# A change to a kernel

A Trainium2 kernel in Tile. Each change is traced through the code before it is run; then its result is given, and at the end why.

## The inputs

From the reference program:

~~~python
D_MODEL = 1024
BATCH = 1
SEQ = 512
DEPTH = 2
GRID_W = 64
CTX_LEN = 256
MLA_HEADS = 4
MLA_Q_RANK = 256
MLA_KV_RANK = 128
MLA_NOPE = 128
MLA_ROPE = 64
MLA_V = 128
MLA_SCALE = (MLA_NOPE + MLA_ROPE) ** -0.5
Q_BLOCK = 128
ROPE_BASE = 10000.0
ML_HEADS = 4
ML_DH = 64
ML_W = ML_HEADS * ML_DH
ML_CHUNK = 128
LRU_W = 256
LRU_BLOCKS = 4
LRU_BD = LRU_W // LRU_BLOCKS
CONV_W = 4
CONV_LEFT = 2
LRU_C = 8.0
D_FF = 4 * D_MODEL
EPS = 1e-6
MLA_IN = MLA_Q_RANK + MLA_KV_RANK + MLA_ROPE
ML_IN = 4 * ML_W + 4 * ML_HEADS
LRU_IN = 2 * LRU_W
D_IN = MLA_IN + ML_IN + LRU_IN
MIX_W = MLA_HEADS * MLA_V + ML_W + LRU_W
kernel_name = "hymba_style_mla_mlstm_rglru_diffusion_trunk"
_drawn_inputs = setup_inputs
def setup_inputs(seed: int = 0) -> dict:
    key = jax.random.key(seed)
    ks = jax.random.split(key, 24)
    L = DEPTH
    nrm = lambda k, shape, s: jax.random.normal(k, shape, jnp.float32) * s
    gk = jax.random.split(ks[11], 4)
    f_bias = jnp.linspace(3.0, 6.0, ML_HEADS, dtype=jnp.float32)
    ml_gate_bias = jnp.concatenate([
        nrm(gk[0], (L, ML_HEADS), 0.1),
        f_bias + nrm(gk[1], (L, ML_HEADS), 0.1),
        nrm(gk[2], (L, ML_HEADS), 0.1),
        f_bias + nrm(gk[3], (L, ML_HEADS), 0.1)], axis=-1)
    a0 = jax.random.uniform(ks[18], (L, 2, LRU_W), jnp.float32, minval=0.9, maxval=0.999)
    return {
        "x": nrm(ks[0], (BATCH, SEQ, D_MODEL), 1.0),
        "c": nrm(ks[1], (BATCH, D_MODEL), 1.0),
        "ctx": nrm(ks[2], (BATCH, CTX_LEN, D_MODEL), 1.0),
        "c_ctx": nrm(ks[3], (D_MODEL,), 1.0),
        "w_mod": nrm(ks[4], (L, D_MODEL, 6 * D_MODEL), 0.5 * D_MODEL ** -0.5),
        "b_mod": nrm(ks[5], (L, 6 * D_MODEL), 0.02),
        "w_in": nrm(ks[6], (L, D_MODEL, D_IN), D_MODEL ** -0.5),
        "mla_g_q": 1.0 + nrm(ks[7], (L, MLA_Q_RANK), 0.1),
        "mla_w_uq": nrm(ks[8], (L, MLA_Q_RANK, MLA_HEADS * (MLA_NOPE + MLA_ROPE)), MLA_Q_RANK ** -0.5),
        "mla_g_kv": 1.0 + nrm(ks[9], (L, MLA_KV_RANK), 0.1),
        "mla_w_ukv": nrm(ks[10], (L, MLA_KV_RANK, MLA_HEADS * (MLA_NOPE + MLA_V)), MLA_KV_RANK ** -0.5),
        "ml_gate_bias": ml_gate_bias,
        "lru_conv_w": nrm(ks[12], (L, CONV_W, LRU_W), CONV_W ** -0.5),
        "lru_conv_b": nrm(ks[13], (L, LRU_W), 0.02),
        "lru_w_a": nrm(ks[14], (L, 2, LRU_BLOCKS, LRU_BD, LRU_BD), LRU_BD ** -0.5),
        "lru_b_a": nrm(ks[15], (L, 2, LRU_W), 0.02),
        "lru_w_x": nrm(ks[16], (L, 2, LRU_BLOCKS, LRU_BD, LRU_BD), LRU_BD ** -0.5),
        "lru_b_x": nrm(ks[17], (L, 2, LRU_W), 0.02),
        "lru_lam": jnp.log(a0) - jnp.log1p(-a0),
        "w_out": nrm(ks[19], (L, MIX_W, D_MODEL), MIX_W ** -0.5),
        "w_ff1": nrm(ks[20], (L, D_MODEL, D_FF), D_MODEL ** -0.5),
        "w_ff2": nrm(ks[21], (L, D_FF, D_MODEL), D_FF ** -0.5),
        "final_g": 1.0 + nrm(ks[22], (D_MODEL,), 0.1),
    }
def setup_inputs(seed=0):
    import zlib
    import numpy as np
    out = dict(_drawn_inputs(seed))
    spreads = {}
    factors = {'mla_g_q': 8.0, 'mla_g_kv': 6.301, 'lru_conv_b': 4.437, 'lru_b_a': 31.519, 'lru_b_x': 8.0}
    for name, (base, spread) in spreads.items():
        noise = np.random.default_rng([zlib.crc32(name.encode()), seed]).standard_normal(out[name].shape)
        drawn = base * np.exp(spread * noise) if base else spread * noise
        out[name] = __import__('jax').numpy.asarray(drawn.astype(out[name].dtype))
    for name, factor in factors.items():
        out[name] = (out[name] * factor).astype(out[name].dtype)
    return out
~~~

## The kernel

This version passes the check below. Parts that the changes do not touch are left out, as marked.

~~~python
from contextlib import ExitStack
import numpy as np
import concourse.bass as bass
import concourse.tile as tile
from concourse import mybir
from concourse._compat import with_exitstack
F32 = mybir.dt.float32
F32R = mybir.dt.float32r
I32 = mybir.dt.int32
AF = mybir.ActivationFunctionType
OP = mybir.AluOpType
AX = mybir.AxisListType
PSUM = bass.MemoryType.PSUM
L = 2
D = 1024
NK = 8
SEQ = 512
CTX = 256
T = CTX + SEQ
NB = T // 128
NF = 32
FB = 4
NMR = 5
PACE = {"gates": (1.0, 0.79), "lru": (0.93, 0.86), "mod": (1.89, 0.0), "ml": (0.93, 1.21), "tail": (1.5, 1.5),
        "ybc": (3.0, 1.94), "att": (1.0, 0.85), "dot5": (6.0, 0.0), "dot": (7.44, 0.0), "steps": (1.2, 1.2), "pairs": (1.0, 1.0)}
MB = 1
EPS = 1e-6
H = 4
NOPE = 128
ROPE = 64
VD = 128
QR = 256
KVR = 128
SCALE = (NOPE + ROPE) ** -0.5
DH = 64
GRID_W = 64
NEG = -1e30
COL_CONVW, COL_CONVB, COL_BA, COL_BX = 0, 8, 10, 14
COL_GQ, COL_GKV, COL_GB, COL_BMOD = 18, 20, 21, 22
NCOL_L = 70
COL_FG = L * NCOL_L
COL_C = COL_FG + 8
NCOLS = COL_C + 16
CST_ID, CST_COS, CST_SIN, CST_MASK = 0, 128, 128 + SEQ, 128 + 2 * SEQ
NCST = 1408
BOTH = [(0, CTX), (CTX, T)]
LAT = [(CTX, T)]
HALVES = [(CTX, CTX + SEQ // 2), (CTX + SEQ // 2, T)]
PO = 1024 - T
@with_exitstack
def trunk_kernel(ctx, tc, ins, out, dbg=None):
    nc = tc.nc
    dma = nc.sync.dma_start
    act = nc.scalar.activation
    V = nc.vector
    mm = nc.tensor.matmul
    const = ctx.enter_context(tc.tile_pool(name="const", bufs=1))
    wp = ctx.enter_context(tc.tile_pool(name="wp", bufs=3))
    sl = ctx.enter_context(tc.tile_pool(name="sl", bufs=1))
    sp = ctx.enter_context(tc.tile_pool(name="sp", bufs=2))
    pp = ctx.enter_context(tc.tile_pool(name="pp", bufs=1, space=PSUM))
    dp = ctx.enter_context(tc.tile_pool(name="dp", bufs=1, space=bass.MemoryType.DRAM))
    gdma = nc.gpsimd.dma_start
    SLOTS = {"u": 16, "z": 16, "lx": 4, "ls": 4, "aw": 3}
    SB = 3120
    def slot(tag, name, dt=F32, shape=None):
        return view(sl.tile([128, SB // 4], dt, tag=tag, bufs=SLOTS[tag], name=name), shape)
    def view(t, shape):
        if shape is None:
            return t[:, :T]
        n = int(np.prod(shape))
        names = "abcd"[:len(shape)]
        return t[:, :n].rearrange(f"p ({' '.join(names)}) -> p {' '.join(names)}",
                                  **{c: v for c, v in zip(names[1:], shape[1:])})
    def ps2(name="p2"):
        return pp.tile([128, 1024], F32, tag="p2", bufs=3, name=name)
    def ps1(name="p1"):
        return pp.tile([128, 512], F32, tag="p1", bufs=2, name=name)
    def dump(key, ap):
        if dbg is not None and key in dbg:
            dma(dbg[key], ap)
    ident = const.tile([128, 128], F32, name="ident")
    dma(ident, ins["cst"][:, CST_ID:CST_ID + 128])
    cols = const.tile([128, NCOLS], F32, name="cols")
    dma(cols, ins["cols"])
    x = [const.tile([128, T], F32, name=f"x{k}") for k in range(NK)]
    cst = const.tile([128, NCST - 128], F32, name="cst")
    cosT, sinT = cst[:, 0:SEQ], cst[:, SEQ:2 * SEQ]
    mask = cst[:, 2 * SEQ:2 * SEQ + 256].rearrange("p (d t) -> p d t", d=2)
    lams = const.tile([128, L, 4], F32, name="lams")
    ones = const.tile([128, 1], F32, name="ones")
    nc.any.memset(ones, 1.0)
    nhalf = const.tile([128, 24], F32, name="nhalf")
    nc.any.memset(nhalf, -0.5)
    fold = const.tile([128, 2], F32, name="fold")
    V.reduce_sum(fold, ident.rearrange("p (j r) -> p r j", j=4)[:, 0:2], axis=AX.X)
    def col(l, c):
        return cols[:, l * NCOL_L + c:l * NCOL_L + c + 1]
    def run(g):
        for _ in g:
            pass
    def chain(*gens):
        for g in gens:
            yield from g
    def until(cond):
        while not cond():
            yield 0.3
    def slow(g, f):
        for c in g:
            yield f * c
    def weave(*gens):
        at = [[0.0, i, g] for i, g in enumerate(gens)]
        while any(e[2] is not filler for e in at):
            e = min(at)
            c = next(e[2], None)
            if c is None:
                at.remove(e)
            else:
                e[0] += c
                yield c
    def split_raw(src, shape, eng=None):
        raw = wp.tile(shape, F32, tag="raw", bufs=3, name="raw")
        dma(raw, src)
        hi = wp.tile(shape, F32R, tag="whi", name="whi")
        lo = wp.tile(shape, F32R, tag="wlo", name="wlo")
        nc.scalar.copy(hi, raw)
        (eng or V).tensor_tensor(lo, raw, hi.bitcast(F32), op=OP.subtract)
        return hi, lo
    def split_act(src, a, b, tag, name, shape=None, tag2=None):
        hi = slot(tag, name + "h", F32R, shape)
        lo = slot(tag2 or tag, name + "l", F32R, shape)
        h, w = (hi[:, a:b], lo[:, a:b]) if shape is None else (hi, lo)
        nc.scalar.copy(h, src)
        V.tensor_tensor(w, src, h.bitcast(F32), op=OP.subtract)
        return hi, lo
    PASSES = ((0, 0), (0, 1), (1, 0))
    def mm3(dst, w, r, first, last):
        for i, (a, b) in enumerate(PASSES):
            mm(dst, w[a], r[b], start=first and i == 0, stop=last and i == 2)
    def dense(ps, wk, rk, segs, M=128, po=PO):
        n = len(wk)
        for k in range(n):
            for i, (a, b) in enumerate(PASSES):
                for t0, t1 in segs:
                    mm(ps[:M, po + t0:po + t1], wk[k][a], rk[k][b][:, t0:t1],
                       start=(k == 0 and i == 0), stop=(k == n - 1 and i == 2))
            yield 1e-3 * (segs[-1][1] - segs[0][0]) * 1.3
    def rsqrt(v, n):
        y = sp.tile([128, 24], F32, tag="rsq", bufs=2, name="rsq")[:, :n]
        nc.gpsimd.tensor_tensor(y, v, nhalf[:, :n], op=OP.pow)
        return y
    class Norm:
        def __init__(self, segs, n, name):
            self.segs, self.n, self.name = segs, n, name
            self.acc = None
        def add(self, c, segs=None):
            a, e = (segs or self.segs)[0][0], (segs or self.segs)[-1][1]
            if self.acc is None:
                self.acc, self.has = slot("z", self.name + "acc"), set()
            if a not in self.has:
                self.has.add(a)
                act(self.acc[:, a:e], c[:, a:e], AF.Square)
            else:
                sq = slot("aw", self.name + "sq")
                act(sq[:, a:e], c[:, a:e], AF.Square)
                V.tensor_tensor(self.acc[:, a:e], self.acc[:, a:e], sq[:, a:e], op=OP.add)
        def columns(self, seg, out=None):
            a, e = seg
            nb = (e - a) // 128
            ps = ps1("nps")
            for i in range(nb):
                mm(ps[:, i:i + 1], self.acc[:, a + 128 * i:a + 128 * i + 128], ones, start=True, stop=True)
            v = sp.tile([128, 24], F32, tag="rsv", bufs=2, name="rsv")
            V.tensor_scalar(v[:, :nb], ps[:, :nb], 1.0 / self.n, EPS, op0=OP.mult, op1=OP.add)
            return ps, rsqrt(v[:, :nb], nb)
        def spread(self, seg, ps, y):
            for i in range((seg[1] - seg[0]) // 128):
                mm(ps[:, 128 * i:128 * i + 128], y[:, i:i + 1].to_broadcast([128, 128]), ident, start=True, stop=True)
            return ps[:, :seg[1] - seg[0]]
        def rinv(self, seg):
            return self.spread(seg, *self.columns(seg))
    cs = const.tile([128, NK, 32], F32, name="cs")
    nc.gpsimd.memset(cs, 0.0)
    act(cs[:, :, 0:2], cols[:, COL_C:COL_C + 16].rearrange("p (k r) -> p k r", r=2), AF.Silu)
    modv = [const.tile([128, 6, NK, 2], F32, name=f"mod{l}") for l in range(L)]
    def mod_vec(l, v, pace):
        ps = ps1("modp")
        for k in range(NK):
            w = wp.tile([128, D], F32, tag="raw", bufs=3, name="modw")
            dma(w, ins["w_mod"][k * 128:(k + 1) * 128, v * D:(v + 1) * D])
            for j in range(4):
                mm(ps[32 * j:32 * j + 32, :256], cs[:, k, :], w[:, 256 * j:256 * j + 256],
                   start=(k == 0), stop=(k == NK - 1))
            if k < NK - 1:
                yield pace
        st = sp.tile([128, 256], F32, tag="vw", bufs=2, name="modst")
        V.tensor_copy(st, ps[:, :256])
        pt = ps1("modt")
        for hh in range(2):
            nc.tensor.transpose(pt[:, 128 * hh:128 * hh + 128], st[:, 128 * hh:128 * hh + 128], ident)
        b0 = l * NCOL_L + COL_BMOD + v * NK
        for hh in range(2):
            o = modv[l][:, v].rearrange("p (j e) r -> p e j r", e=2)[:, hh]
            i0 = pt[:, 128 * hh:128 * hh + 128].rearrange("p (j r) -> p j r", j=4)[:, :, 0:2]
            i1 = cols[:, b0:b0 + NK].rearrange("p (j e) -> p e j", e=2)[:, hh].unsqueeze(2).to_broadcast([128, 4, 2])
            V.tensor_tensor(o, i0, i1, op=OP.add)
        if v in (1, 4):
            V.tensor_scalar(modv[l][:, v], modv[l][:, v], 1.0, None, op0=OP.add)
        yield pace
    def mod_rows(rows):
        for r in range(2):
            for i in range(2):
                rows.append(slot("z", "cb", shape=[512]))
        rows.append(slot("z", "modjunk", shape=[512]))
        for r in range(2):
            for i in range(2):
                dma(rows[4], ins["crow"][r:r + 1, 512 * i:512 * i + 512].to_broadcast([128, 512]))
                act(rows[2 * r + i], rows[4], AF.Silu)
                yield 1.0
    def mod_dot(l, v, pace, rows):
        junk = rows[4]
        acc = sp.tile([128, NK, 2, 2], F32, tag="modacc", bufs=1, name="modacc")
        for m in range(NK):
            w = wp.tile([128, D], F32, tag="raw", bufs=3, name="modw")
            dma(w, ins["w_modT"][6 * l + v - NMR, m])
            for r in range(2):
                for i in range(2):
                    V.scalar_tensor_tensor(junk, w[:, 512 * i:512 * i + 512], 1.0, rows[2 * r + i], op0=OP.mult, op1=OP.mult,
                                           accum_out=acc[:, m, i, r:r + 1])
            yield pace
        o = modv[l][:, v]
        V.tensor_tensor(o, acc[:, :, 0], acc[:, :, 1], op=OP.add)
        b0 = l * NCOL_L + COL_BMOD + v * NK
        V.tensor_tensor(o, o, cols[:, b0:b0 + NK].unsqueeze(2).to_broadcast([128, NK, 2]), op=OP.add)
        if v in (1, 4):
            V.tensor_scalar(o, o, 1.0, None, op0=OP.add)
        yield pace
    def mod_load(j, tags):
        ws = []
        for k in range(NK):
            ws.append(slot(next(tags), "modw", shape=[2, 256]))
            dma(ws[k], ins["w_mod"][128 * k:128 * k + 128].rearrange("p (v c) -> p v c", c=D)[:, 0:2, 256 * j:256 * j + 256])
        return ws
    def mod_block(j, ws):
        ps = ps1("modp")
        for k in range(NK):
            mm(ps[32 * (k % 4):32 * (k % 4) + 32], cs[:, k, :], ws[k], start=(k < 4), stop=(k >= 4))
        st = sp.tile([128, 2, 2, 128], F32, tag="nd", bufs=2, name="modst")
        V.tensor_copy(st, ps.rearrange("p (v h c) -> p v h c", v=2, h=2))
        pt = ps1("modt")
        for v in range(2):
            for h in range(2):
                o = 4 * v + 2 * h
                mm(pt[:, o:o + 2], st[:, v, h], fold, start=True, stop=True)
        b = cols[:, COL_BMOD:COL_BMOD + 2 * NK].rearrange("p (v m) -> p v m", v=2)[:, :, 2 * j:2 * j + 2]
        o = modv[0][:, 0:2, 2 * j:2 * j + 2]
        V.tensor_tensor(o, pt[:, 0:8].rearrange("p (v h r) -> p v h r", v=2, r=2),
                        b.unsqueeze(3).to_broadcast([128, 2, 2, 2]), op=OP.add)
        V.tensor_scalar(o[:, 1], o[:, 1], 1.0, None, op0=OP.add)
    def cond(seg):
        return 1 if seg[0] == 0 else 0
    def new_u():
        return [(slot("u", "uh", F32R), slot("u", "ul", F32R)) for _ in range(NK)]
    def modulate(l, v, s, rinv, chunks, u):
        r, Q = cond(s), slice(*s)
        for k in chunks:
            xn = slot("aw", "xn")
            scale, shift = [modv[l][:, v + i, k, r:r + 1] for i in (1, 0)]
            V.scalar_tensor_tensor(xn[:, Q], x[k][:, Q], scale, rinv, op0=OP.mult, op1=OP.mult)
            hi, lo = u[k]
            act(hi[:, Q], xn[:, Q], AF.Identity, bias=shift)
            V.scalar_tensor_tensor(lo[:, Q], xn[:, Q], shift, hi[:, Q].bitcast(F32), op0=OP.add, op1=OP.subtract)
    class Modulated:
        EARLY = 6
        def __init__(self, l, v, segs, norm):
            self.l, self.v, self.segs, self.norm = l, v, segs, norm
        def early(self):
            s = self.segs[0]
            self.u, self.rinv = new_u(), self.norm.rinv(s)
            yield
            for k in range(0, self.EARLY, 2):
                modulate(self.l, self.v, s, self.rinv, (k, k + 1), self.u)
                yield
        def finish(self, first):
            s, e = self.segs
            modulate(self.l, self.v, s, self.rinv, range(self.EARLY, NK), self.u)
            for k in range(NK // 2):
                first.step(s, k)
            y = self.norm.columns(e)
            for k in range(NK // 2, NK):
                first.step(s, k)
            rinv = self.norm.spread(e, *y)
            for k in range(NK):
                modulate(self.l, self.v, e, rinv, (k,), self.u)
                first.step(e, k)
                yield 2e-3 * (e[1] - e[0])
    class Output:
        def __init__(self, segs, norm):
            self.segs, self.norm = segs, norm
        def span(self, s):
            rinv = self.norm.rinv(s)
            for k in range(NK):
                if k % 2 == 0:
                    yield
                o = slot("u", "o")
                V.scalar_tensor_tensor(o[:, s[0]:s[1]], x[k][:, s[0]:s[1]], cols[:, COL_FG + k:COL_FG + k + 1],
                                       rinv, op0=OP.mult, op1=OP.mult)
                (dma, nc.scalar.dma_start)[k % 2](out[:, k, s[0] - CTX:s[1] - CTX], o[:, s[0]:s[1]])
        def early(self):
            yield from self.span(self.segs[0])
        def finish(self):
            run(self.span(self.segs[1]))
    def gated_add(l, v, m, ps, segs, po=PO):
        for s in segs:
            r = cond(s)
            V.scalar_tensor_tensor(x[m][:, s[0]:s[1]], ps[:, po + s[0]:po + s[1]],
                                   modv[l][:, v, m, r:r + 1], x[m][:, s[0]:s[1]],
                                   op0=OP.mult, op1=OP.add)
    def wchunks(hl):
        return [(hl[0][:, k], hl[1][:, k]) for k in range(NK)]
    def out_proj(l, y, sweeps, norm, after):
        early = after.early()
        for i, segs in enumerate(sweeps):
            for mp in range(NK // 2):
                w = split_raw(ins["w_outc"][l, 0, mp], [128, 2, 4, 128])
                for mi in range(2):
                    m = 2 * mp + mi
                    ps = ps2("outp")
                    yield from dense(ps, [(w[0][:, mi, j], w[1][:, mi, j]) for j in range(4)], y, segs)
                    gated_add(l, 2, m, ps, segs)
                    if i and mp:
                        next(early, None)
                    norm.add(x[m], segs)
    class First:
        def __init__(self, wks, rk, Ms):
            self.wks, self.rk, self.Ms = wks, rk, Ms
            self.ps = [ps2("first") for _ in wks]
        def step(self, s, k):
            for ps, wk, M in zip(self.ps, self.wks, self.Ms):
                for i, (a, b) in enumerate(PASSES):
                    mm(ps[:M, PO + s[0]:PO + s[1]], wk[k][a][:, :M], self.rk[k][b][:, s[0]:s[1]],
                       start=(k == 0 and i == 0), stop=(k == NK - 1 and i == 2))
    def in_chunk(l, u, c, segs, got, M=128):
        w = wchunks(split_raw(ins["w_inc"][l, c], [128, NK, 128]))
        ps = ps2("inp")
        yield from dense(ps, [(a[:, :M], b[:, :M]) for a, b in w], u, segs, M)
        got(ps)
    def in_gates(l, u, z):
        z["kg"] = slot("z", "kg")
        z["spare"] = [slot("lx", "xp", shape=[SB // 4]) for _ in range(2)]
        z["xb"] = [t[:, :T + 6] for t in z["spare"]]
        for xp in z["xb"]:
            nc.any.memset(xp[:, 0:2], 0.0)
            nc.any.memset(xp[:, CTX + 2:CTX + 5], 0.0)
            nc.any.memset(xp[:, T + 5:T + 6], 0.0)
        if l:
            w = [wchunks(split_raw(ins["w_inc"][l, c], [128, NK, 128])) for c in range(3)]
        else:
            raw, hi, lo = [[wp.tile([128, NK, 128], dt, tag=t, bufs=3, name=t) for _ in range(3)]
                           for t, dt in (("raw", F32), ("whi", F32R), ("wlo", F32R))]
            def load(j):
                for c in range(3):
                    dma(raw[c][:, 2 * j:2 * j + 2], ins["w_inc"][l, c, :, 2 * j:2 * j + 2])
            def split(j):
                for c in range(3):
                    r, h, o = [t[c][:, 2 * j:2 * j + 2] for t in (raw, hi, lo)]
                    nc.scalar.copy(h, r)
                    nc.gpsimd.tensor_tensor(o, r, h.bitcast(F32), op=OP.subtract)
            z["load"], z["split"] = load, split
            w = [wchunks(t) for t in zip(hi, lo)]
        first = First(w, u, [80, 128, 128])
        yield first
        act(z["kg"][:80], first.ps[0][:80, PO:], AF.Identity, bias=col(l, COL_GB)[:80])
        for xp, ps in zip(z["xb"], first.ps[1:]):
            nc.scalar.copy(xp[:, 2:2 + CTX], ps[:, PO:PO + CTX])
            nc.scalar.copy(xp[:, CTX + 5:T + 5], ps[:, PO + CTX:])
    def in_kvq(l, u, z, t0):
        z["kt"] = [slot("z", "kt", shape=[NB, 128]) for _ in range(2)]
        z["vt"] = [slot("z", "vt", shape=[NB, 2, DH + 1]) for _ in range(2)]
        for t in z["vt"]:
            nc.any.memset(t[:, :, :, DH:DH + 1], 1.0)
        for half in range(2):
            ws = [split_raw(ins["w_inkv"][l, half, i], [128, 4, 256]) for i in range(2)]
            for b in range(NB):
                ps = ps2("kvp")
                for k in range(NK):
                    w = ws[k // 4]
                    bs = slice(128 * b, 128 * b + 128)
                    mm3(ps[:, :256], (u[k][0][:, bs], u[k][1][:, bs]),
                        (w[0][:, k % 4], w[1][:, k % 4]), k == 0, k == NK - 1)
                    if k % 2:
                        yield 0.66
                for p in range(2):
                    pv = ps[:, 128 * p:128 * p + 128]
                    if half == 0:
                        nc.scalar.copy(z["kt"][p][:, b], pv)
                    else:
                        nc.scalar.copy(z["vt"][p][:, b, :, 0:DH], pv.rearrange("p (h d) -> p h d", h=2))
        z["q"] = [slot("z", "mlq") for _ in range(2)]
        for c in range(2):
            yield from in_chunk(l, u, 3 + c, BOTH if t0 == 0 else LAT,
                                lambda ps: act(z["q"][c][:, t0:], ps[:, PO + t0:], AF.Copy, scale=DH ** -0.5))
    def in_mla(l, u, z, t0):
        lat = BOTH if t0 == 0 else LAT
        z["ckv"] = slot("z", "ckv")
        def got_kv(ps):
            nc.scalar.copy(z["ckv"], ps[:, PO:])
            norm = Norm(BOTH, KVR, "ckvn")
            norm.add(z["ckv"])
            for s in BOTH:
                V.scalar_tensor_tensor(z["ckv"][:, s[0]:s[1]], z["ckv"][:, s[0]:s[1]], col(l, COL_GKV), norm.rinv(s),
                                       op0=OP.mult, op1=OP.mult)
        yield from in_chunk(l, u, 9, BOTH, got_kv)
        norm = Norm(lat, QR, "cqn")
        z["cq"] = []
        for c in range(2):
            def got(ps):
                norm.add(ps[:, PO:])
                g = col(l, COL_GQ + c)
                hi, lo = slot("z", "cqh", F32R), slot("z", "cql", F32R)
                act(hi[:, t0:], ps[:, PO + t0:], AF.Copy, scale=g)
                V.scalar_tensor_tensor(lo[:, t0:], ps[:, PO + t0:], g, hi[:, t0:].bitcast(F32),
                                       op0=OP.mult, op1=OP.subtract)
                z["cq"].append((hi, lo))
            yield from in_chunk(l, u, 10 + c, lat, got)
        qs = sp.tile([128, 2, NB], F32, tag="qsc", bufs=1, name="qsc")
        for s in lat:
            b = slice(s[0] // 128, s[1] // 128)
            _, y = norm.columns(s)
            V.tensor_scalar(qs[:, 0, b], y, SCALE, None, op0=OP.mult)
            V.tensor_scalar(qs[:, 1, b], y, -SCALE, None, op0=OP.mult)
        z["qsc"] = qs
        yield 0.5
    def in_outgates(l, u, z, t0):
        mla_keys(l, z)
        z["o"], z["gates"] = [slot("z", "o") for _ in range(2)], 0
        lat = BOTH if t0 == 0 else LAT
        for c in range(2):
            yield from in_chunk(l, u, 7 + c, lat,
                                lambda ps: act(z["o"][c][:, t0:], ps[:, PO + t0:], AF.Tanh, scale=0.5))
            z["gates"] += 1
        for c in range(2):
            def got(ps):
                g = slot("aw", "gelu")
                act(g[:, t0:], ps[:, PO + t0:], AF.Gelu_apprx_tanh)
                V.tensor_tensor(z["gb"][c][:, t0:], z["gb"][c][:, t0:], g[:, t0:], op=OP.mult)
                dump(f"yC{c}.{l}", z["gb"][c])
            yield from in_chunk(l, u, 5 + c, lat, got)
    def lru(l, z, t0):
        wl = wp.tile([128, 2, 2, 2, 128], F32, tag="raw", bufs=3, name="lruw")
        dma(wl, ins["w_lru"][l])
        lam = lams[:, l]
        t = sp.tile([128, 6, 4], F32, tag="lrus", bufs=1, name="lrus")
        V.tensor_scalar(t[:, 0], lam, -1.0, None, op0=OP.mult)
        V.tensor_tensor(t[:, 1], t[:, 0], lam, op=OP.max)
        act(t[:, 1], t[:, 1], AF.Exp, scale=-1.0)
        V.tensor_scalar(t[:, 2], t[:, 1], 2.0, None, op0=OP.add)
        V.reciprocal(t[:, 2], t[:, 2])
        V.tensor_tensor(t[:, 2], t[:, 1], t[:, 2], op=OP.mult)
        V.tensor_tensor(t[:, 3], t[:, 2], t[:, 2], op=OP.mult)
        V.memset(t[:, 4], 1.0 / 17.0)
        for n in (15, 13, 11, 9, 7, 5, 3, 1):
            V.tensor_tensor(t[:, 4], t[:, 4], t[:, 3], op=OP.mult)
            V.tensor_scalar(t[:, 4], t[:, 4], 1.0 / n, None, op0=OP.add)
        V.tensor_tensor(t[:, 4], t[:, 4], t[:, 2], op=OP.mult)
        V.tensor_scalar(t[:, 4], t[:, 4], 2.0, None, op0=OP.mult)
        V.scalar_tensor_tensor(t[:, 4], t[:, 0], 0.0, t[:, 4], op0=OP.max, op1=OP.add)
        V.tensor_scalar(t[:, 5], t[:, 4], -4.0, None, op0=OP.mult)
        hb = sp.tile([128, 8], F32, tag="lrub", bufs=1, name="lrub")
        V.tensor_scalar(hb, cols[:, l * NCOL_L + COL_BA:l * NCOL_L + COL_BA + 8], 0.5, None, op0=OP.mult)
        yield 1.0
        z["gb"] = [slot("z", "gb") for _ in range(2)]
        for c in range(2):
            xp = z["xb"][c]
            xst = slot("lx", "xs", shape=[SB // 4])
            z["spare"].append(xst)
            xs = xst[:, :T]
            w = [col(l, COL_CONVW + 4 * c + j) for j in range(4)]
            for a, b, off in ((0, CTX, 0), (CTX, T, 3)):
                V.tensor_scalar(xs[:, a:b], xp[:, a + off:b + off], w[0], col(l, COL_CONVB + c),
                                op0=OP.mult, op1=OP.add)
                for j in range(1, 4):
                    V.scalar_tensor_tensor(xs[:, a:b], xp[:, a + off + j:b + off + j], w[j], xs[:, a:b],
                                           op0=OP.mult, op1=OP.add)
                    yield 0.4
            sg, sp_ = {}, {}
            for d in range(2):
                for g in range(2):
                    ps = ps2("lrup")
                    for a, b in BOTH:
                        mm(ps[:, PO + a:PO + b], wl[:, g, d, c], xs[:, a:b], start=True, stop=True)
                    st = slot("ls", "sig", shape=[SB // 4])
                    if c == 1:
                        sp_[d, g] = st
                    s = st[:, :T]
                    act(s, ps[:, PO:], AF.Tanh, scale=0.5, bias=hb[:, 4 * g + 2 * d + c:4 * g + 2 * d + c + 1])
                    sg[d, g] = s
                    yield 1.3
            z["spare"] += [sp_[k] for k in ((0, 1), (1, 1), (0, 0), (1, 0)) if k in sp_]
            av, wv = [], []
            for d in range(2):
                cz = t[:, 5, 2 * d + c:2 * d + c + 1]
                r, i = sg[d, 0], sg[d, 1]
                a = slot("aw", "lru_a")
                act(a, r, AF.Exp, scale=cz, bias=cz)
                act(r, r, AF.Tanh, scale=cz, bias=cz)
                V.scalar_tensor_tensor(i, i, 1.0, xs, op0=OP.add, op1=OP.mult)
# ... lines 508 to 518 left out
            for d in range(2):
# ... lines 520 to 523 left out
                else:
                    for s0, s1, ini in ((0, CTX, 0.0), (CTX, T, h[:, 0:1])):
                        V.tensor_tensor_scan(h[:, s0:s1][:, ::-1], a[:, s0:s1][:, ::-1], i[:, s0:s1][:, ::-1],
                                             initial=ini, op0=OP.mult, op1=OP.add)
# ... lines 528 to 531 left out
    R = 36
    def ml_gates(l, z):
        kg = z["kg"]
        def row(tag, name, init=False):
            t = slot(tag, name)[:R]
            if init:
                nc.any.memset(t, 0.0)
            return t
# ... lines 540 to 548 left out
        V.scalar_tensor_tensor(lf, fg, 0.0, lf, op0=OP.min, op1=OP.subtract)
# ... lines 550 to 556 left out
        V.tensor_tensor_scan(m[0:4], lf[0:4], ig[0:4], initial=0.0, op0=OP.add, op1=OP.max)
        for s0, s1, ini in ((0, CTX, 0.0), (CTX, T, m[32:36, 0:1])):
            V.tensor_tensor_scan(m[32:36, s0:s1][:, ::-1], lf[32:36, s0:s1][:, ::-1], ig[32:36, s0:s1][:, ::-1],
                                 initial=ini, op0=OP.add, op1=OP.max)
# ... lines 561 to 571 left out
        V.tensor_tensor(r, bb, m, op=OP.subtract)
# ... lines 573 to 583 left out
        P = slice(0, 4)
        V.tensor_copy(w2[P, 0:128], r[P, 0:128])
        V.tensor_tensor(c3(w2[P, 128:]), c3(r[P, 128:]), bc(m[P, 127:T - 1:128], NB - 1), op=OP.add)
        P = slice(32, 36)
# ... lines 588 to 603 left out
        wold = sp.tile([128, 2, 2, NB], F32, tag="wold", bufs=1, name="wold")
# ... lines 605 to 614 left out
        rd = dp.tile([2, 4, T], F32, name=f"r{l}")
# ... lines 616 to 619 left out
    def mlstm(l, z, t0):
        b0 = t0 // 128
        r, colt, wold = z["r"], z["colt"], z["wold"]
        def ccol(i, off, d, h, b):
            c = off + 32 * d + h
            return colt[i][:, b, c:c + 1]
# ... lines 626 to 635 left out
        C = [view(t, [NB, 2, DH + 1]) for t in z["spare"][4:6]]
# ... lines 637 to 639 left out
        for i in range(NB - 1):
            for d in range(2):
                b, nb = order[d][i], order[d][i + 1]
                vw = sp.tile([128, H, DH + 1], F32, tag="vw", bufs=2, name="vw")
# ... lines 644 to 664 left out
        B = slice(b0, NB)
        sT, nd = {}, {}
        def weights(h, d, w):
            w["w"] = wT = slot("aw", "wT")
            gdma(wT[:, t0:], r[d, h:h + 1, t0:].to_broadcast([128, T - t0]))
            for b in range(b0, NB):
                V.scalar_tensor_tensor(wT[:, 128 * b:128 * b + 128], wT[:, 128 * b:128 * b + 128], ccol(0, 0, d, h, b),
                                       mask[:, d], op0=OP.add, op1=OP.add)
            act(wT[:, t0:], wT[:, t0:], AF.Exp)
        def scores(h):
            p, hp = h // 2, slice(64 * (h % 2), 64 * (h % 2) + 64)
            sT[h] = ps2("sT")
            for b in range(b0, NB):
                bs = slice(128 * b, 128 * b + 128)
                mm(sT[h][:, PO + 128 * b:PO + 128 * b + 128], kT[p][hp, bs], z["q"][p][hp, bs], start=True, stop=True)
        def inter(h):
            p, hp = h // 2, slice(64 * (h % 2), 64 * (h % 2) + 64)
            for d in range(2):
                nd[h, d] = sp.tile([128, NB, DH + 1], F32, tag="nd", bufs=2, name="nd")
# ... lines 684 to 694 left out
        def products(h, d, w):
            p, j, wT = h // 2, h % 2, w["w"]
            w["pn"] = ps1("pn")
            for b in range(b0, NB):
                mm(w["pn"][:, 65 * b:65 * b + 65], wT[:, 128 * b:128 * b + 128], z["vt"][p][:, b, j], start=True, stop=True)
        def output(h, d, w):
            p, j = h // 2, h % 2
            nd_ = nd.pop((h, d))
            V.tensor_tensor(nd_[:, B], nd_[:, B], w["pn"][:, 65 * b0:65 * NB].rearrange("p (b c) -> p b c", c=65), op=OP.add)
            den = sp.tile([128, NB, 1], F32, tag="den", bufs=2, name="den")
# ... lines 705 to 714 left out
        def finish(p):
            ms = sp.tile([128, NB, 2], F32, tag="hms", bufs=2, name="hms")
            sq = slot("aw", "hsq", shape=[NB, 2, DH])
            act(sq[:, B], hsum[p][:, B], AF.Square)
            V.reduce_sum(ms[:, B], sq[:, B], axis=AX.X)
            V.tensor_scalar(ms[:, B], ms[:, B], 4.0 / DH, 4.0 * EPS, op0=OP.mult, op1=OP.add)
            ri = rsqrt(ms[:, B].rearrange("p b h -> p (b h)"), nbl * 2).rearrange("p (b h) -> p b h", h=2)
            yield PACE["tail"][l]
            for j in range(2):
                V.tensor_tensor(hsum[p][:, B, j], hsum[p][:, B, j], ri[:, :, j:j + 1].to_broadcast([128, nbl, DH]),
                                op=OP.mult)
                yield 0.4
            yield from until(lambda: z["gates"] > p)
            pt = ps2("hT")
            for b in range(b0, NB):
                nc.tensor.transpose(pt[:, PO + 128 * b:PO + 128 * b + 128],
                                    hsum[p][:, b].rearrange("p h d -> p (h d)"), ident)
            V.scalar_tensor_tensor(z["o"][p][:, t0:], z["o"][p][:, t0:], 1.0, pt[:, PO + t0:], op0=OP.add, op1=OP.mult)
            dump(f"yB{p}.{l}", z["o"][p])
            yield 1.3
        steps = [(h, d, {}) for h in range(H) for d in range(2)]
        f = nbl / NB
        for i in range(len(steps) + 1):
# ... lines 738 to 740 left out
            if i:
# ... lines 742 to 751 left out
                if i == 4:
                    side = finish(0)
                elif i > 4:
                    for _ in range(2):
                        yield next(side, 0.0)
        yield from side
        yield from finish(1)
        z["spare"].clear()
    def wsl(w, a):
        return w[0][:, a:a + 128], w[1][:, a:a + 128]
    def mla_keys(l, z):
        kr, sw = [view(t, None) for t in z["spare"][6:8]]
        kg = z["kg"]
        for g in range(2):
            gdma(kr[64 * g:64 * g + 64], kg[0:64])
        for g in range(4):
            gdma(sw[32 * g:32 * g + 32, CTX:], kg[32 * (1 - g % 2):32 * (1 - g % 2) + 32, CTX:])
        z["krsw"] = kr, sw
    def mla_queries(l, z, t0):
# ... lines 771 to 775 left out
        def rotary(p):
            x0, x1 = ps2("qrp"), ps2("qrp")
            yield from dense(x0, [wsl(wr, 256 * c + 128 * p) for c in range(2)], z["cq"], lat)
            yield from dense(x1, [wsl(wr, 512 + 256 * c + 128 * p) for c in range(2)], z["cq"], LAT)
            xr, sw = slot("aw", "xr"), slot("aw", "sw")
            if t0 == 0:
                nc.scalar.copy(xr[:, :CTX], x0[:, PO:PO + CTX])
            V.tensor_tensor(sw[:, CTX:], x1[:, PO + CTX:], sinT, op=OP.mult)
            V.tensor_tensor(xr[:, CTX:], x0[:, PO + CTX:], cosT, op=OP.mult)
            V.tensor_tensor(xr[:, CTX:], xr[:, CTX:], sw[:, CTX:], op=OP.add)
            for j in range(2):
                a, b = slice(64 * j, 64 * j + 64), slice(64 - 64 * j, 128 - 64 * j)
# ... lines 788 to 791 left out
        def nope(h):
            ps = ps2("qnp")
            yield from dense(ps, [wsl(wn, 512 * c + 128 * h) for c in range(2)], z["cq"], lat)
            qn[h] = split_act(ps[:, PO + t0:], t0, T, "u", "qn")
        def latent(h):
            ps = ps2("qkp")
            yield from dense(ps, [wsl(wuk, 128 * h)], [qn.pop(h)], lat)
            z["qk"].append(split_act(ps[:, PO + t0:], t0, T, "uuzz"[h], "qk"))
        def tokens():
            pt = ps2("ckvT")
            for b in range(NB):
                nc.tensor.transpose(pt[:, PO + 128 * b:PO + 128 * b + 128], z["ckv"][:, 128 * b:128 * b + 128], ident)
            z["ckvT"] = split_act(pt[:, PO:], 0, T, "u", "ckvT")
            z["ckvn"] = split_act(z["ckv"], 0, T, "u", "ckv")
            yield 1.0
        def keys():
            kr, sw = z["krsw"]
            V.tensor_tensor(sw[:, CTX:], sw[:, CTX:], sinT, op=OP.mult)
            V.tensor_tensor(kr[:, CTX:], kr[:, CTX:], cosT, op=OP.mult)
            V.tensor_tensor(kr[:, CTX:], kr[:, CTX:], sw[:, CTX:], op=OP.add)
            z["kr"] = split_act(kr, 0, T, "z", "krhl")
            dump(f"kr.{l}", kr)
            yield 1.0
        yield from chain(nope(0), rotary(0), latent(0), nope(1), tokens(), rotary(1), latent(1), nope(2), keys(),
                         nope(3), latent(2), latent(3))
    def attention(l, z, t0):
        lat = BOTH if t0 == 0 else LAT
        ckv, ckvT, kr = z["ckvn"], z["ckvT"], z["kr"]
        raw = wp.tile([128, 512], F32, tag="raw", bufs=3, name="raw")
        dma(raw, ins["w_uv"][l])
        wuv = split_act(raw, 0, 512, "u", "wuv")
        z["yA"] = []
        def scores(b):
# ... lines 825 to 827 left out
            S = ps2("S")
# ... lines 829 to 836 left out
            mx = sp.tile([128, 4], F32, tag="mx", bufs=4, name="mx")
# ... lines 838 to 859 left out
        def values(b):
# ... lines 861 to 870 left out
            if b["last"]:
                ps = ps2("yA")
                run(dense(ps, [wsl(wuv, VD * b["h"])], [ol], lat))
                z["yA"].append(split_act(ps[:, PO + t0:], t0, T, "zuuz"[b["h"]], "yA"))
        blocks = []
        for h in range(H):
            head = {}
            for s0, s1 in lat:
                for g0 in range(s0, s1, 256):
                    g = {"g0": g0}
                    for qi in range(2):
                        q0 = g0 + 128 * qi
                        blocks.append({"h": h, "hp": slice(64 * (h % 2), 64 * (h % 2) + 64), "qs": slice(q0, q0 + 128),
                                       "nkey": CTX if s0 == 0 else T, "g": g, "qi": qi, "head": head,
                                       "last": q0 + 128 == T})
        n = len(blocks)
        for i in range(n + 2):
            if i < n:
                scores(blocks[i])
                yield 2.0 * blocks[i]["nkey"] / T
            yield from until(lambda: not z["spare"])
            if 0 <= i - 1 < n:
                transpose(blocks[i - 1])
                yield 1.2 * blocks[i - 1]["nkey"] / T
            if 0 <= i - 2 < n and blocks[i - 2]["qi"] == 1:
                values(blocks[i - 2])
                yield 1.9 * blocks[i - 2]["nkey"] / T + blocks[i - 2]["last"]
    def mlp(l, segs, sweeps, mod, norm, after):
        t0 = segs[0][0]
        u = mod.u
        def act2(f, ps):
            t = slot("aw", "hrelu")
            act(t[:, t0:], ps[:, PO + t0:], AF.Relu)
            act(t[:, t0:], t[:, t0:], AF.Square)
            hi = slot("z", "hh", F32R)
            lo = slot("lx" if f % 2 else "ls", "hl", F32R)
            V.tensor_copy(hi[:, t0:], t[:, t0:])
            V.tensor_tensor(lo[:, t0:], t[:, t0:], hi[:, t0:].bitcast(F32), op=OP.subtract)
            return hi, lo
        def ff1(f):
            hs = []
            if f == 0:
                first = First([wchunks(split_raw(ins["w_ff1c"][l, i], [128, NK, 128])) for i in range(3)], u, [128] * 3)
                yield from mod.finish(first)
                hs = [act2(f, ps) for ps in first.ps]
            for i in range(len(hs), FB):
                w = wchunks(split_raw(ins["w_ff1c"][l, f * FB + i], [128, NK, 128]))
                ps = ps2("ff1")
                yield from dense(ps, w, u, segs)
                hs.append(act2(f, ps))
            h[f] = hs
        def ff2(f):
            early = after.early()
            for n, sg in enumerate(sweeps if f == NF // FB - 1 else [segs]):
                for mp in range(NK // 2):
                    w = split_raw(ins["w_ff2c"][l, f, mp], [128, 2, FB, 128])
                    for mi in range(2):
                        m = 2 * mp + mi
                        ps = ps2("ff2")
                        yield from dense(ps, [(w[0][:, mi, i], w[1][:, mi, i]) for i in range(FB)], h[f], sg)
                        gated_add(l, 5, m, ps, sg)
                        if n and mp:
                            next(early, None)
                        if f == NF // FB - 1:
                            norm.add(x[m], sg)
        h = {}
        yield from ff1(0)
        for f in range(1, NF // FB):
            yield from ff1(f)
            yield from ff2(f - 1)
            del h[f - 1]
        yield from ff2(NF // FB - 1)
    tags = iter(["z"] * 13 + ["ls"] * 4 + ["lx"] * 2 + ["z"] * 13)
    norm = Norm([(0, T)], D, "n1")
    for k in range(NK):
        dma(x[k][:, :CTX], ins["ctxT"][:, k])
        dma(x[k][:, CTX:], ins["xT"][:, k])
        norm.add(x[k])
        mm(ps1("warm"), ident, x[k][:, :512], start=True, stop=True)
    filler = None
    for l in range(L):
        last = l == L - 1
        segs = LAT if last else BOTH
# ... lines 954 to 956 left out
        if l == 0:
# ... lines 958 to 963 left out
            z["load"](1)
            rinv, ps = slot("z", "rinv"), ps2("nsp")
            norm.spread((0, T), ps[:, PO:], norm.columns((0, T))[1])
            nc.scalar.copy(rinv, ps[:, PO:])
            z["split"](0)
            mod_block(0, modw[0])
            for j in range(4):
                for s in BOTH:
                    modulate(l, 0, s, rinv[:, s[0]:s[1]], (2 * j, 2 * j + 1), u)
                if j < 2:
                    modw[j + 2] = mod_load(j + 2, tags)
                    z["load"](j + 2)
                steps = [(s, k) for k in (2 * j, 2 * j + 1) for s in BOTH]
                for i, (s, k) in enumerate(steps + [(0, 0)]):
# ... lines 978 to 980 left out
                    if i < 4:
                        first.step(s, k)
            dma(lams, ins["lams"])
            dma(cst, ins["cst"][:, 128:])
        else:
            u = after.u
            g = in_gates(l, u, z)
            run(after.finish(next(g)))
        run(g)
        filler = chain(*[mod_vec(0, v, PACE["mod"][0]) for v in range(2, 5)]) if l == 0 else None
        side = [filler] if filler else []
        run(weave(in_kvq(l, u, z, t0), slow(ml_gates(l, z), PACE["gates"][l]), slow(lru(l, z, t0), PACE["lru"][l]), *side))
        run(chain(*side))
        def ybc():
            y = [split_act(t[:, t0:], t0, T, tg, "yBC") for t, tg in zip(z["o"] + z["gb"], "zzzz")]
            for mp in range(NK // 2):
                w = split_raw(ins["w_outc"][l, 1, mp], [128, 2, 4, 128])
                for mi in range(2):
                    for s in segs:
                        ps = ps1("outp")
                        yield from dense(ps, [(w[0][:, mi, j], w[1][:, mi, j]) for j in range(4)], y, [s], po=-s[0])
                        gated_add(l, 2, 2 * mp + mi, ps, [s], po=-s[0])
        run(weave(chain(in_mla(l, u, z, t0), in_outgates(l, u, z, t0), mla_queries(l, z, t0),
                        slow(attention(l, z, t0), PACE["att"][l])),
                  chain(slow(mlstm(l, z, t0), PACE["ml"][l]), until(lambda: "yA" in z), slow(ybc(), PACE["ybc"][l]))))
        spans = [s for sw in sweeps for s in sw]
        norm = Norm(segs, D, "n2")
        mod = Modulated(l, 3, spans, norm)
        run(out_proj(l, z["yA"], sweeps, norm, mod))
        dump(f"xmid{l}", x[0])
        norm = Norm(segs, D, "n1")
        after = Output(spans, norm) if last else Modulated(l + 1, 0, spans, norm)
        if l == 0:
            rows = []
# ... lines 1015 to 1017 left out
        side = [filler] if filler else []
        run(weave(mlp(l, segs, sweeps, mod, norm, after), *([filler] if filler else [])))
        run(filler or ())
        dump(f"xend{l}", x[0])
    after.finish()
def _layout(i):
    f = np.float32
    A = np.ascontiguousarray
    a = {}
    a["xT"] = A(i["x"][0].T.reshape(NK, 128, SEQ).transpose(1, 0, 2))
    a["ctxT"] = A(i["ctx"][0].T.reshape(NK, 128, CTX).transpose(1, 0, 2))
    wm = i["w_mod"].reshape(L, D, 6, D)
    a["w_mod"] = A(wm[0, :, :NMR].reshape(D, NMR * D))
# ... lines 1031 to 1062 left out
    for l in range(L):
# ... lines 1064 to 1071 left out
        c[:, o + COL_BMOD:o + COL_BMOD + 48] = i["b_mod"][l].reshape(48, 128).T
    c[:, COL_FG:COL_FG + 8] = i["final_g"].reshape(8, 128).T
    cc = np.stack([i["c"][0].reshape(8, 128).T, i["c_ctx"].reshape(8, 128).T], axis=-1)
    c[:, COL_C:COL_C + 16] = cc.reshape(128, 16)
    a["cols"] = c
    a["lams"] = A(i["lru_lam"].reshape(L, 4, 128).transpose(2, 0, 1))
    a["crow"] = np.stack([i["c"][0], i["c_ctx"]])
# ... lines 1079 to 1085 left out
    k[:, CST_COS:CST_COS + SEQ] = np.tile(co, (4, 1))
# ... lines 1087 to 1092 left out
def kernel(**inputs):
    import concourse.bacc as bacc
    from concourse.bass_utils import run_bass_kernel_spmd
    arrays = _layout({k: np.asarray(v) for k, v in inputs.items()})
    nc = bacc.Bacc("TRN2", target_bir_lowering=False, num_devices=1)
    aps = {k: nc.dram_tensor(f"in_{k}", v.shape, mybir.dt.from_np(v.dtype), kind="ExternalInput").ap()
           for k, v in arrays.items()}
    out = nc.dram_tensor("out_T", (128, NK, SEQ), F32, kind="ExternalOutput").ap()
# ... lines 1101 to 1106 left out
~~~

## The check

Each version is built for the chip and then run in the instruction-level simulator with its race detector on. The run must end, and the outputs must be finite and agree with the reference within bounds. A version can fail by a data race, a semaphore race, a deadlock, NaN or inf, wrong values, a read of memory that it has not written, or a refusal by the build. The simulator fills memory that was never written with NaN and refuses most reads of bytes that still belong to an earlier tile. Tile gives a tile its slot at its first write; tiles of one tag take their slots in the order in which the code first writes them, while other ready work may be reordered; a deadlock over slots is found when the kernel is built. The race detector takes semaphore waits and drains, with what follows from them, as order. Queue order serves between TensorE's matmuls and transposes, except in the row-tile case below; on another engine it does not order a compute instruction's write after an earlier compute instruction's read, whatever the distance. It also counts as data races, when nothing orders them, two engines on one PSUM bank and 32-partition quadrant, reads included; two matmuls from different row tiles of one tiling mode into one bank and quadrant; and two Pool instructions in which different Q7 cores both read or both write the same 16 partitions, the cores being counted from each operand's start partition. A wait on an engine's compute instruction covers its earlier compute instructions. Most reads of SBUF or PSUM bytes last written under another tensor's name are refused, padding included.

## Change 1, to the kernel above

~~~diff
--- before.py
+++ after.py
@@ -297,19 +297,26 @@
     class Output:
         def __init__(self, segs, norm):
             self.segs, self.norm = segs, norm
-        def span(self, s):
-            rinv = self.norm.rinv(s)
+        def chunk(self, s, rinv, k):
+            o = slot("u", "o")
+            V.scalar_tensor_tensor(o[:, s[0]:s[1]], x[k][:, s[0]:s[1]], cols[:, COL_FG + k:COL_FG + k + 1],
+                                   rinv, op0=OP.mult, op1=OP.mult)
+            (dma, nc.scalar.dma_start)[k % 2](out[:, k, s[0] - CTX:s[1] - CTX], o[:, s[0]:s[1]])
+        def early(self):
+            s = self.segs[0]
+            self.rinv, self.rest = self.norm.rinv(s), list(range(NK))
+            yield
+            while self.rest:
+                self.chunk(s, self.rinv, self.rest.pop(0))
+                yield
+        def finish(self):
+            s, e = self.segs
+            y = self.norm.columns(e)
+            for k in self.rest:
+                self.chunk(s, self.rinv, k)
+            rinv = self.norm.spread(e, *y)
             for k in range(NK):
-                if k % 2 == 0:
-                    yield
-                o = slot("u", "o")
-                V.scalar_tensor_tensor(o[:, s[0]:s[1]], x[k][:, s[0]:s[1]], cols[:, COL_FG + k:COL_FG + k + 1],
-                                       rinv, op0=OP.mult, op1=OP.mult)
-                (dma, nc.scalar.dma_start)[k % 2](out[:, k, s[0] - CTX:s[1] - CTX], o[:, s[0]:s[1]])
-        def early(self):
-            yield from self.span(self.segs[0])
-        def finish(self):
-            run(self.span(self.segs[1]))
+                self.chunk(e, rinv, k)
     def gated_add(l, v, m, ps, segs, po=PO):
         for s in segs:
             r = cond(s)
~~~

### Trace

1. The diff has one hunk, in class `Output`.
 - `span` is removed. A new `chunk(s, rinv, k)` holds the body of one output chunk: tag "u", one VectorE op reading x[k], cols and a PSUM rinv, and one DMA on the SP or ACT queue.
 - `early` becomes a generator that stores `self.rinv` and `self.rest`, then yields after every chunk rather than every two.
 - `finish` becomes a plain function: `columns(e)` first (tags "p1", "rsv", "rsq"), then the chunks left in `self.rest`, then `spread(e, *y)`, then eight chunks of e.

2. Who drives `early`? In `ff2`, `early = after.early()` creates a generator on each call, and creation runs none of its body. `next(early, None)` runs only under `if n and mp:`. For f = 0..6 the list is `[segs]`, so n = 0 and the generator is never started. For f = 7 the list is `sweeps`.
 The lines that set `sweeps` (954 to 956) are left out. `spans` flattens them, and `Modulated.finish` already unpacks `s, e = self.segs` from the same `spans`, so in layer 1 there are exactly two spans, and the new unpack succeeds. For the n = 1 branch to give the passing version its first half of output, the two spans must lie in separate sweeps.

3. Trip count. In sweep n = 1, mp = 1, 2, 3 and mi = 0, 1 give six calls.
 - Call 1 computes rinv, sets rest = [0..7] and yields.
 - Call 2 does chunk 0, call 3 chunk 1, call 4 chunk 2, call 5 chunk 3, call 6 chunk 4.
 - The generator then stays suspended with rest = [5, 6, 7].

 In the old code, call 1 did rinv and calls 2 to 5 did two chunks each, so all eight chunks finished inside the sweep. Could chunks 5 to 7 be lost? `for k in self.rest: self.chunk(s, self.rinv, k)` in `finish` emits them. `pop(0)` removes an index before its chunk is emitted, and the yield comes after that chunk, so none is repeated or skipped. All eight slices of `out` for s are written once.

4. How is `finish` called? `Output` is built only when `last` is true, and the call after the loop is `after.finish()`. The body contains no `yield`, so it executes at once. The call with an argument, `run(after.finish(next(g)))`, is in the `else` of `if l == 0` in layer 1; there `after` is the `Modulated` made in layer 0. The signatures match.

5. Is the data for rinv of s ready at call 1? It reads `self.acc[:, a...]` over the first span. `norm.add(x[m], sg)` for all eight m of that span ran in sweep 0. The sweep-1 adds write the second span's columns of the same tile, which are different bytes. This point in the program is also where the old code called `rinv`. In `finish`, `columns(e)` follows the last `norm.add` of sweep 1, so all eight squares are in the sum.

6. Now the PSUM lifetime, the main novelty. Tag "p1" has bufs=2. The rinv of s sits in one slot, say A, from call 1 until chunk 7 of s. While A is live, `columns(e)` calls `ps1("nps")` and first writes another tile. Does any third tile of the tag come between?
 - `ff2` uses `ps2`.
 - In layer 1 `filler` is None by `if l == 0 else None`, so no `mod_vec` or `mod_dot` runs beside `mlp`.
 - `warm`, `outp` and the MLA norms all precede.

 So e takes slot B, whose earlier tile is the n2 norm's tile for its second span. That tile's readers are the `modulate` calls in `mod.finish`, inside `ff1(0)`, long past. Nothing here waits on a later instruction: B's release does not depend on A's. A build deadlock over p1 is excluded.

7. Bank conflicts. In `finish`, TensorE writes two columns of bank B, VectorE reads them into `v`, and GpSimd raises `v` to the power -0.5 in SBUF only. VectorE meanwhile runs chunks 5, 6, 7 reading bank A, and `spread` writes 256 columns of bank B. A and B are different banks: a [128, 512] fp32 tile is 2 KiB per partition, a full bank. The Trainium skill's PSUM page ties collisions to the same bank and quadrant, so A's reads do not meet B's writes. Within B, the spread matmuls overwrite what the VectorE `tensor_scalar` read. They read `y`, which comes from `v`, so true dependencies order them behind that read, and Tile tracks the write after read as well.

8. Values in bank B. The two column matmuls and the two spread matmuls all use `start=True, stop=True`. Each start clears has_written bits over the bank without touching data, as the PSUM page says, and no group stays open across another. The overwrites give rinv for e. Its index range is local: `ps[:, :256]` pairs with `x[k][:, s0:s1]` of width 256, and the same holds for s.

9. The scratch tiles `rsv` and `rsq` have bufs=2. The s pair is finished once its spread ran. The e pair takes the other slots; `y` for e stays live across three VectorE chunks that allocate neither tag.

10. Tag "u" has 16 slots. The output tiles are first written in the order s0..s7, e0..e7, sixteen in all, exactly as before. The slots' previous holders are the MLP's `mod.u` pairs, last read by `ff1(7)`, issued before `ff2(7)`. No slot has to be reused among the sixteen outputs. Each `o` is written over s[0]:s[1] and the DMA reads just those columns, so no unwritten bytes are read.

11. Are x values final? Chunks of s read the first half of x[k], finished in sweep 0. Sweep 1's `gated_add` changes only the second half. The e chunks are emitted after all of sweep 1, so they read the finished second half by a tracked read after write. Delaying chunks 5 to 7 moves reads later, with no writer of that half left.

12. Operands of the moved op are unchanged: one PSUM tensor (rinv), one SBUF tensor, a [128,1] SBUF scalar and an SBUF output, all starting at partition 0. The two SBUF reads share a quadrant, and the single PSUM input meets the skill's limit of one. The DMAs keep their k parity across SP and ACT and write disjoint slices of `out`.

13. Weighing: every chunk is emitted once, with its data final. The riskiest access is the read of `self.rinv` in chunks 5 to 7 while `columns(e)` already holds a p1 tile. It is closed by `bufs=2` on tag "p1" and by the absence of a third p1 tile between. The forecast is a pass, with small doubt left for the unseen `sweeps` line.

Verdict before the run: it passes the check (chance of passing: 96 in 100).

### Result

The version passed the check.

## Why change 1 passed

A near version produced NaN or inf:

~~~text
output 0 (1, 512, 1024): relative error nan (under 2e-2 is asked for); farthest at (0, 0, 640): nan for -1.5227597951889038; 98304 of 524288 elements are not finite
~~~

From that version to this one:

~~~diff
--- before.py
+++ after.py
@@ -298,20 +298,24 @@
         def __init__(self, segs, norm):
             self.segs, self.norm = segs, norm
-        def chunks(self, s, rinv):
+        def chunk(self, s, rinv, k):
+            o = slot("u", "o")
+            V.scalar_tensor_tensor(o[:, s[0]:s[1]], x[k][:, s[0]:s[1]], cols[:, COL_FG + k:COL_FG + k + 1],
+                                   rinv, op0=OP.mult, op1=OP.mult)
+            (dma, nc.scalar.dma_start)[k % 2](out[:, k, s[0] - CTX:s[1] - CTX], o[:, s[0]:s[1]])
+        def early(self):
+            s = self.segs[0]
+            self.rinv, self.rest = self.norm.rinv(s), list(range(NK))
+            yield
+            while self.rest:
+                self.chunk(s, self.rinv, self.rest.pop(0))
+                yield
+        def finish(self):
+            s, e = self.segs
+            y = self.norm.columns(e)
+            for k in self.rest:
+                self.chunk(s, self.rinv, k)
+            rinv = self.norm.spread(e, *y)
             for k in range(NK):
-                o = slot("u", "o")
-                V.scalar_tensor_tensor(o[:, s[0]:s[1]], x[k][:, s[0]:s[1]], cols[:, COL_FG + k:COL_FG + k + 1],
-                                       rinv, op0=OP.mult, op1=OP.mult)
-                (dma, nc.scalar.dma_start)[k % 2](out[:, k, s[0] - CTX:s[1] - CTX], o[:, s[0]:s[1]])
-                yield
-        def early(self):
-            self.rest = self.chunks(self.segs[0], self.norm.rinv(self.segs[0]))
-            yield
-            yield from self.rest
-        def finish(self):
-            s = self.segs[1]
-            y = self.norm.columns(s)
-            run(self.rest)
-            run(self.chunks(s, self.norm.spread(s, *y)))
+                self.chunk(e, rinv, k)
     def gated_add(l, v, m, ps, segs, po=PO):
         for s in segs:
~~~

The weak point is handing chunks 5, 6 and 7 of the first span from `early` to `finish`. The only reference to the early generator is the local `early` in `ff2`. The six `next(early, None)` calls in the second sweep give rinv and chunks 0 to 4. When `ff2` ends, Python drops that suspended generator and closes it. Here the remaining work is the list `self.rest` on the `Output` object. `self.rest.pop(0)` runs before each chunk, so closing the generator at its `yield` loses nothing, and `for k in self.rest:` emits chunks 5 to 7.

In the near version `self.rest` was itself a generator, entered by `yield from self.rest`. Closing the outer generator also closes the one it delegates to. `run(self.rest)` then iterates a finished generator and silently emits nothing. The message fits in count and place: 3 chunks × 128 channels × 256 tokens = 98304 non-finite elements, and (0, 0, 640) is the first channel of chunk 5 at token 0. Those parts of `out` were never written and kept the simulator's NaN fill.

The deciding rule is Python's generator closing, applied to the printed code. No skill page covers it, and the message confirms it by its count.

On a chip. No chip run of this version is shown, and a pass in the simulator leaves that open.

The trace in hindsight. The forecast was right. Step 3 decided it: six calls, five chunks emitted, `rest = [5, 6, 7]` left for `finish`. Its words "The generator then stays suspended" are false: `ff2` ending drops its local `early`, and the generator is closed. The list survives that, so the conclusion stands, but the closing that broke the near version was never examined. The other counts (two p1 slots, sixteen "u" tiles, two column and two spread matmuls) recompute as stated. Step 2 rested on the left-out `sweeps` lines; the near version's 98304 elements, three chunks of 128 × 256, support the two 256-token spans and the six calls.

To carry over. When a kernel builder's Python generator is advanced part-way and its remaining work is finished elsewhere, check who holds the last reference: dropping it closes the generator and any it delegates to by `yield from`, so later instructions are silently never emitted, whereas a list kept on an object survives.
